# A change to a kernel

A Trainium2 kernel in raw Bass. Each change is traced through the code before it is run; then its result is given, and at the end why.

## The inputs

From the reference program:

~~~python
D_MODEL = 1024
BATCH = 1
SEQ = 512
DEPTH = 2
HEAD_DIM = 64
GROUP_HEADS = 4
GROUP_WIDTH = GROUP_HEADS * HEAD_DIM
N_GROUPS = 4
MIX_WIDTH = N_GROUPS * GROUP_WIDTH
BLOCK = 128
NEG_INF = -1e30
FOX_H = GROUP_HEADS
FOX_BIAS_INIT = 3.0
MLA_H = GROUP_HEADS
MLA_Q_RANK = D_MODEL // 4
MLA_KV_RANK = D_MODEL // 8
MLA_NOPE = HEAD_DIM
MLA_ROPE = HEAD_DIM // 2
MLA_V = HEAD_DIM
ROPE_THETA = 10000.0
SB_H = GROUP_HEADS
SWA_H = GROUP_HEADS
SWA_KV_H = 2
WINDOW = 128
D_FF = ((8 * D_MODEL + 767) // 768) * 256
ALPHA = (2.0 * DEPTH) ** 0.25
BETA = (8.0 * DEPTH) ** -0.25
SPLIT_SIZES = (
    FOX_H * HEAD_DIM, FOX_H * HEAD_DIM, FOX_H * HEAD_DIM, FOX_H,
    MLA_Q_RANK, MLA_KV_RANK, MLA_ROPE,
    SB_H * HEAD_DIM, SB_H * HEAD_DIM, SB_H * HEAD_DIM,
    SWA_H * HEAD_DIM, SWA_KV_H * HEAD_DIM, SWA_KV_H * HEAD_DIM,
)
IN_WIDTH = sum(SPLIT_SIZES)
MIX_WIDTH_2 = D_MODEL
DA_WIDTH = MIX_WIDTH_2 // 2
SC_WIDTH = MIX_WIDTH_2 // 4
DA_HEAD_DIM = 64
Q_BLOCK = 128
def setup_inputs(seed=0):
    out = dict(first_inputs(seed))
    for name, value in second_inputs(seed + 1).items():
        if name != "x":
            out[name + "_2"] = value
    return out
def setup_inputs(seed=0):
    import zlib
    import numpy as np
    out = dict(_drawn_inputs(seed))
    spreads = {}
    factors = {'fox_b_f': 26.392,
     'mla_g_q': 8.0,
     'mla_g_kv': 4.183,
     'swa_sinks': 3.68,
     'mix_g': 2.832,
     'ffn1_norm_2': 4.28,
     'lam_k1_2': 5.857,
     'lam_k2_2': 8.0,
     'subln_gain_2': 20.45,
     'lru_conv_b_2': 13.626,
     'lru_ba_2': 170.939,
     'lru_bx_2': 64.0,
     'ffn2_norm_2': 6.345,
     'final_norm_2': 21.102,
     'mix_norm_2': 3.077,
     'lru_wa_2': 3.109}
    for name, (base, spread) in spreads.items():
        noise = np.random.default_rng([zlib.crc32(name.encode()), seed]).standard_normal(out[name].shape)
        drawn = base * np.exp(spread * noise) if base else spread * noise
        out[name] = __import__('jax').numpy.asarray(drawn.astype(out[name].dtype))
    for name, factor in factors.items():
        out[name] = (out[name] * factor).astype(out[name].dtype)
    return out
~~~

## The kernel

This version passes the check below. Parts that the changes do not touch are left out, as marked.

~~~python
from contextlib import ExitStack, contextmanager
import math
import numpy as np
import concourse.bass as bass
from concourse import mybir
F32 = mybir.dt.float32
F32R = mybir.dt.float32r
ALU = mybir.AluOpType
ACT = mybir.ActivationFunctionType
AX = mybir.AxisListType
P = 128
D = 1024
S = 512
DEPTH = 2
HD = 64
DC = D // P
TT = S // P
FF = 2816
FC = FF // P
# ... lines 20 to 23 left out
SLOTS = 4
UNIT = 8 * P
# ... lines 26 to 33 left out
C2 = dict(ffn1=0, mix=8, ffn2=16, sc_w=24, lru_w=30, lru_b=38, ba=40, bx=42, lam=44, subln=46,
          final=47, lq1=55, lk1=56, lq2=57, lk2=58)
# ... lines 36 to 40 left out
LN_HALVED = dict(ln1=DC - 2, ln2=DC - 1)
LN_SOURCE = dict(ln1=("wo",), ln2=("ffn", "down"))
def ln_parts(tag):
    first = LN_HALVED[tag]
# ... lines 45 to 52 left out
GROUP_ITEMS = 2 * TT
# ... lines 54 to 59 stand in the diff
    item = item_at(n)
# ... lines 61 to 63 left out
def turned_at(i):
    return i * (i + 1) // 2
def group_at(n, behind):
    g, at = divmod(n - GROUP_ITEMS - behind, GROUP_ITEMS)
# ... lines 68 to 71 left out
        lo, hi = max(m * T5W, bank * S), min((m + 1) * T5W, (bank + 1) * S)
# ... lines 73 to 101 left out
        for key in mine:
# ... lines 103 to 106 left out
    def done(self, key, n=1):
        assert key not in self.events, (self.name, key)
        self.total += n
        self.events[key] = [self.total, {}]
        self.open[-1].append(key)
        self.counts.found[self.name] = self.events
        return self.sem, n
    def number(self, key, rounds=None):
# ... lines 115 to 117 left out
        value, loops = known[self.name][key]
# ... lines 119 to 122 left out
    def after(self, key, rounds=None):
        return self.sem, self.number(key, rounds)
# ... lines 125 to 130 left out
        (start, _), (later, loops) = known[self.name][first], known[self.name][again]
        name, _, i = self.counts.loops[-1]
# ... lines 133 to 135 left out
    def slot(self, key, depth):
        if not self.counts.known:
            return 0
        value, loops = self.counts.known[self.name][key]
        assert all(each % depth == 0 for each, _ in loops.values()), (self.name, key, loops)
        return (value - self.credit - 1) % depth
def build(nc, t, known):
    counts = Counts(known)
    loop = counts.loop
    with ExitStack() as ctx:
        def sb(name, shape, dt=F32):
            return ctx.enter_context(nc.sbuf_tensor(name, shape, dt))
        def overlay(*entries):
            with ExitStack() as scope:
                return [scope.enter_context(nc.sbuf_tensor(*entry)) for entry in entries]
        counts.signals = []
        def signal(name, credit=0):
            s = Signal(counts, ctx.enter_context(nc.semaphore(name)), name, credit)
            counts.signals.append(s)
            return s
        resid = sb("resid", [P, DC, S])
# ... lines 157 to 159 left out
        ident = sb("ident", [P, P])
# ... lines 161 to 163 left out
        ones = sb("ones", [P, P])
        zero = sb("zero", [P, 2])
        par1 = sb("par1", [P, N1])
        par2 = sb("par2", [P, N2 + 2])
        small = sb("small", [P, 128])
        cum = sb("cum", [4, S])
        sb("to_line", [P, 8])
        scale_by, diag = overlay(("scale_by", [P, S], F32), ("diag", [P, 4 * TT, P], F32))
        aug_k, aug_q = overlay(("aug_k", [P, S], F32R), ("aug_q", [P, 4, S], F32R))
        ln_shift, ln_sum, ln_squares, ln_square = overlay(
# ... lines 174 to 183 stand in the diff
         lat_hi, lat_lo) = overlay(
# ... lines 185 to 189 left out
        _, probs, probs_t = overlay(("kept_through_attention", [P, 30, S], F32), ("probs", [P, 8, S], F32),
# ... lines 191 to 205 stand in the diff
            ("bucket_r", [P, T5W], F32R), ("t5_row", [P, 8, T5W], F32))
# ... lines 207 to 209 left out
        bank_s = [ctx.enter_context(nc.psum_tensor(f"bank_s{i}", [P, S], F32)) for i in range(4)]
        stat_bank = bank_s[3]
# ... lines 212 to 216 left out
        rel_in = signal("rel_in")
# ... lines 218 to 223 stand in the diff
        hi_split = signal("hi_split")
        w_split = signal("w_split", SLOTS)
        w_used = signal("w_used", SLOTS)
        sums = signal("sums")
        scores_ready = signal("scores_ready")
        turned = signal("turned")
        a_read = signal("a_read", 2)
        s_read = signal("s_read", 4)
        x_hi = signal("x_hi")
        squared = signal("squared")
        rooted = signal("rooted")
# ... lines 235 to 237 left out
        v_read = signal("v_read", 2)
        x_lo = signal("x_lo")
        value = signal("value")
        centered = signal("centered")
        scaled = signal("scaled")
        diag_ready = signal("diag_ready")
# ... lines 244 to 247 left out
        dve_step = signal("dve_step")
# ... lines 249 to 271 left out
                    pool.wait_ge(w_used.sem, w_split.before(("unit", u))[1])
                    pool.tensor_tensor(zero[:, 1:2], zero[:, 0:1], zero[:, 0:1], ALU.add)
                    pool.tensor_copy(w_hi[:, u, :], raw[:, u, :]).then_inc(*hi_split.done(("unit", u)))
# ... lines 275 to 278 left out
        def _(pe):
            def a_bank(key):
                pe.wait_ge(*a_read.before(key))
                return bank_a[a_read.slot(key, 2)]
            def v_bank(key):
                pe.wait_ge(*v_read.before(key))
                return bank_v[v_read.slot(key, 2)]
# ... lines 286 to 288 left out
            def unit(key):
                pe.wait_ge(w_split.sem, w_used.number(key))
                return w_used.slot(key, SLOTS)
            def mm3(out, lhs_hi, lhs_lo, rhs_hi, rhs_lo, first, last):
                pe.matmul(out, lhs_hi, rhs_hi, start=first, stop=False)
                pe.matmul(out, lhs_hi, rhs_lo, start=False, stop=False)
                return pe.matmul(out, lhs_lo, rhs_hi, start=False, stop=last)
            def w_tile(u, k, n=P):
                return w_hi[:, u, k * n:(k + 1) * n], w_lo[:, u, k * n:(k + 1) * n]
# ... lines 298 to 305 left out
            def is_split(tag):
                return lambda c: x_lo.after((tag, c))
# ... lines 308 to 321 left out
            def token_sums(key, source, n=0, bank=stat_bank):
                for tile in range(TT):
                    mm = pe.matmul(bank[:, n + tile:n + tile + 1], source[:, tile * P:(tile + 1) * P],
                                   ones[:, 0:1], start=True, stop=True, skip_group_check=True)
                mm.then_inc(*sums.done(key))
            def spread(tag, groups=1, diagonal=diag):
                for g in range(groups):
                    pe.wait_ge(*diag_ready.after((tag, g)))
                    pe.matmul(bank_s[g][:, :], ones[:, :], diagonal[:, g * TT:(g + 1) * TT, :], start=True, stop=True
                              ).then_inc(*sums.done((tag, "spread", g)))
# ... lines 332 to 334 left out
            def early_sums(tag, ready, source):
                pe.wait_ge(*ready)
                token_sums((tag, "sum"), source, 0, a_bank(tag))
# ... lines 338 to 425 left out
            def turn(key, source, n):
                pe.wait_ge(*probs_ready.after(key))
                b = a_bank(key)
# ... lines 429 to 453 stand in the diff
                values_of = dict(fox=lambda j, h: fox_v[:, j, half(h)], mla=lambda j, h: mla_v[:, j, half(h)],
                                 stick=lambda j, h: sw_v[:, j, half(h)],
                                 swa=lambda j, h: sw_v[:, j, 256 + h // 2 * HD:256 + (h // 2 + 1) * HD])[tag]
                for h in PAIRS[tag][p]:
                    pe.wait_ge(*a_read.after((tag, h, TT - 1)))
# ... lines 459 to 546 left out
            def attention():
                scores = dict(fox=fox_scores, mla=mla_scores, stick=stick_scores, swa=swa_scores)
                for n in range(len(STREAM) + TURN_LAG + 1):
# ... lines 550 to 558 left out
                    if item_at(m):
                        tag, p, i = item_at(m)
                        for k, h in enumerate(PAIRS[tag][p]):
# ... lines 562 to 571 stand in the diff
                    n, cut = (i + 1) * P, slice(i * P, (i + 1) * P)
                    lo = max(i - 1, 0) * P
                    banks = s_banks([("diff", h, i, m) for m in range(2)])
                    for m, b in enumerate(banks):
                        pe.matmul(b[:, 0:n], mix2[half(m), h, cut], da_k[half(m), h, 0:n], start=True, stop=True)
                    for m, b in enumerate(banks):
                        pe.matmul(b[:, lo:n], ident_r[:, :], t5_hi[:, 2 * h + m, 256 - (n - lo):256],
                                  start=False, stop=True, skip_group_check=True)
# ... lines 580 to 589 stand in the diff
            pe.wait_ge(*dve_step.after("rel_lo"))
# ... lines 591 to 644 left out
            with loop(pe, "layer2", DEPTH):
# ... lines 646 to 653 left out
                for n in range(2):
# ... lines 655 to 690 stand in the diff
        @block.scalar
        def _(act):
            def a_bank(key):
                return bank_a[a_read.slot(key, 2)]
            def split_hi(tag, c, source, dest=xn_hi):
                act.activation(dest[:, c, :], source, ACT.Copy).then_inc(*x_hi.done((tag, c)))
            def split_hi_half(tag, c, s, source):
                act.activation(xn_hi[:, c, HALVES[s]], source, ACT.Copy).then_inc(*x_hi.done((tag, c, s)))
            def square(key, source, out):
                act.activation(out, source, ACT.Square).then_inc(*squared.done(key))
            def root(tag, groups):
                act.wait_ge(*dve_step.after((tag, "var")))
                act.activation(small[:, 16:16 + groups * TT], small[:, 0:groups * TT], ACT.Sqrt
                               ).then_inc(*rooted.done(tag))
            def copy_bank(key, ready, out, rows=slice(0, P), n=S, func=ACT.Copy, **kw):
                act.wait_ge(*ready.after(key))
                act.activation(out, a_bank(key)[rows, 0:n], func, **kw).then_inc(*a_read.done(key))
            def apply_norm(tag, groups, per, dest):
                for c in range(groups * per):
                    last = c % per == per - 1
                    act.wait_ge(*(scaled if last else value).after((tag, c)))
                    split_hi(tag, c, work[:, c % 4, :], dest)
# ... lines 713 to 716 left out
            def keep_sums(key, g):
                act.wait_ge(*sums.after((key, "sum")))
                act.activation(small[:, g * TT:(g + 1) * TT], a_bank(key)[:, 0:TT], ACT.Copy).then_inc(*a_read.done(key))
# ... lines 720 to 785 left out
            def exp_item(key, slot, n, item):
                act.wait_ge(*row_max.after(key))
# ... lines 788 to 802 stand in the diff
                tag, p, i = item_at(m)
                lo, n = first_block(tag, i), i + 1 - first_block(tag, i)
# ... lines 805 to 918 left out
            act.wait_ge(*par2_in.after("first"))
            act.wait_ge(*x_lo.after(("ln2", DC - 1, 1)))
            gained("first", C2["ffn1"], lambda c: None)
            with loop(act, "layer2", DEPTH) as l:
# ... lines 923 to 929 stand in the diff
                    copy_bank(("lg", n), w_used, lru_g[:, n, :])
                for n in range(2):
                    copy_bank(("scc", n), w_used, sc_c[:, n, :])
# ... lines 933 to 940 stand in the diff
                act.activation(small[:, 96:98], lam, ACT.Abs).then_inc(*act_step.done("lam_abs"))
                act.wait_ge(*act_step.after("lam_abs"))
# ... lines 943 to 950 stand in the diff
                                  bias=par2[:, C2[column] + c:C2[column] + c + 1])
                act.wait_ge(*a_read.after(("gate", "i", 1)))
                act.wait_ge(*dve_step.after("s8"))
                for c in range(2):
                    act.activation(lru_a[:, c, :], gate_r[:, c, :], ACT.Exp, scale=small[:, 104 + c:105 + c]
                                   ).then_inc(*act_step.done(("lru_a", c)))
                    act.activation(gate_r[:, c, :], gate_r[:, c, :], ACT.Tanh, scale=small[:, 102 + c:103 + c]
                                   ).then_inc(*act_step.done(("tanh", c)))
                for c in range(2):
                    act.wait_ge(*dve_step.after(("mult2", c)))
                    act.activation(gate_r[:, c, :], gate_r[:, c, :], ACT.Sqrt).then_inc(*act_step.done(("mult", c)))
# ... lines 962 to 988 stand in the diff
                ffn_scaled("ffn2", "rms3")
                act.wait_ge(*par2_in.after("next"))
                gained("next", C2["ffn1"], lambda c: act.wait_ge(*v_read.after(("ffn2", "down", c))))
            root("final", 1)
        @block.vector
        def _(dve):
            def v_bank(key):
                return bank_v[v_read.slot(key, 2)]
            def step(ins, key):
                ins.then_inc(*dve_step.done(key))
                dve.wait_ge(*dve_step.after(key))
            def split_lo(tag, c, source, hi=xn_hi, lo=xn_lo):
                dve.wait_ge(*x_hi.after((tag, c)))
                dve.tensor_tensor(lo[:, c, :], source, hi[:, c, :].bitcast(F32), ALU.subtract
                                  ).then_inc(*x_lo.done((tag, c)))
# ... lines 1004 to 1014 left out
            def inverse_root(tag, groups, n, eps, source=stat_bank):
                dve.tensor_scalar(small[:, 0:groups * TT], source[:, 0:groups * TT], 1.0 / n, eps,
                                  ALU.mult, ALU.add).then_inc(*dve_step.done((tag, "var")))
                inverse(tag, groups)
# ... lines 1019 to 1058 left out
            def times_factor(out, signalled, ready, source=None):
                dve.wait_ge(*ready)
                dve.tensor_tensor(out, out if source is None else source, scale_by[:, :], ALU.mult).then_inc(*signalled)
# ... lines 1062 to 1123 left out
                dve.tensor_tensor(work[:, 3, :], resid[:, 0, :], resid[:, 1, :], ALU.add).then_inc(*added.done((tag, "first")))
# ... lines 1125 to 1363 left out
            with loop(dve, "layer2", DEPTH):
# ... lines 1365 to 1376 left out
                for c in range(2):
# ... lines 1378 to 1380 left out
                    for d in (1, 2, 3):
                        ins = dve.scalar_tensor_tensor(out=xr[:, c, d:S], in0=lru_x[:, c, 0:S - d], scalar=w(3 - d),
                                                       in1=xr[:, c, d:S], op0=ALU.mult, op1=ALU.add)
                        step(ins, ("lconv", c, d) if d < 3 else ("xr", c))
                for n in range(2):
                    key = ("scx", n)
                    times_factor(sc_c[:, n, :], dve_step.done(("scc", n)), a_read.after(("scc", n)))
                    times_factor(sc_x[:, n, :], v_read.done(key), w_used.after(key), v_bank(key)[:, :])
# ... lines 1389 to 1404 stand in the diff
                dve.wait_ge(*act_step.after("lam_exp"))
# ... lines 1406 to 1420 left out
                dve.tensor_scalar(small[:, 126:127], small[:, 68:69], par2[:, N2:N2 + 1], None, ALU.subtract
# ... lines 1422 to 1432 stand in the diff
                    step(dve.tensor_scalar(lru_x[:, c, :], gate_r[:, c, :], 1.0, None, ALU.add), ("t1", c))
# ... lines 1434 to 1439 stand in the diff
                    step(dve.tensor_tensor(xr[:, c, :], xr[:, c, :], gate_r[:, c, :], ALU.mult), ("b", c))
# ... lines 1441 to 1443 left out
                    dve.tensor_tensor(mix2[:, 6 + c, :], lru_x[:, c, :], lru_g[:, c, :], ALU.mult
                                      ).then_inc(*dve_step.done(("mix2", 6 + c)))
                for tile in (1, 3):
# ... lines 1447 to 1453 stand in the diff
                            key, k = ("diff", h, i, m), 32 + 2 * (n % 8) + m
# ... lines 1455 to 1457 left out
                    if 1 <= n <= len(heads):
                        h, i = heads[n - 1]
                        w, k, slot = (i + 1) * P, 2 * ((n - 1) % 8), (n - 1) % 4 * 2
                        dve.wait_ge(*s_read.after(("diff", h, i, 1)))
# ... lines 1462 to 1465 left out
                                               None, ALU.mult), ("p0", h, i))
# ... lines 1467 to 1485 stand in the diff
                dve.wait_ge(*par2_in.after("next"))
                down("ffn2", lambda c: gained_lo("next", C2["ffn1"], c))
            factor("final")
            for c in range(DC):
                dve.scalar_tensor_tensor(out=resid[:, c, :], in0=resid[:, c, :], scalar=col(par2, C2, "final", c),
                                         in1=scale_by[:, :], op0=ALU.mult, op1=ALU.mult).then_inc(*scaled.done(("final", c)))
# ... lines 1492 to 1494 left out
def _proj_units(w):
    return [_cols_unit(w[:, c:c + P]) for c in range(0, w.shape[1], P)]
def _row_units(w):
    per = UNIT // w.shape[1]
    return [w[n * per * P:(n + 1) * per * P].reshape(per, P, -1).transpose(1, 0, 2).reshape(P, UNIT)
            for n in range(DC // per)]
# ... lines 1501 to 1508 left out
def _units(a):
# ... lines 1510 to 1516 left out
        first = np.zeros((D, P), np.float32)
# ... lines 1518 to 1536 left out
        out += _proj_units(wo) + _ffn_units(a["w_gate"][l], a["w_up"][l], a["w_down"][l])
# ... lines 1538 to 1546 stand in the diff
    return np.stack(out).reshape(UNITS // SLOTS, SLOTS, P, UNIT)
def _parameters(a):
    pairs = [0, 2, 1, 3]
    par1 = np.zeros((DEPTH, P, N1), np.float32)
    par2 = np.zeros((DEPTH + 1, P, N2 + 2), np.float32)
    lru_w = np.zeros((DEPTH, P, 4, P), np.float32)
# ... lines 1553 to 1582 left out
    par2[DEPTH] = par2[DEPTH - 1]
    return par1, par2, lru_w
def _tables():
    at = np.arange(P)
# ... lines 1587 to 1605 left out
    return dict(ident=np.eye(P, dtype=f32), mask=causal, strict=strict,
                bucket_of=bucket_of, rope=np.ascontiguousarray(rope), alibi=np.ascontiguousarray(alibi))
def arrays(inputs):
    a = {k: np.asarray(v) for k, v in inputs.items()}
    par1, par2, lru_w = _parameters(a)
# ... lines 1611 to 1613 left out
def program(nc, ins):
    t = {name: nc.dram_tensor(f"in_{name}", a.shape, F32, kind="ExternalInput").ap() for name, a in ins.items()}
    t["out"] = nc.dram_tensor("out_0", (P, DC, S), F32, kind="ExternalOutput").ap()
    rows = nc.dram_tensor("t5_rows", (8, P, T5W), F32, kind="Internal")
# ... lines 1618 to 1623 left out
    ins = arrays(inputs)
# ... lines 1625 to 1633 left out
~~~

## The check

Each version is built for the chip and then run in the instruction-level simulator with its race detector on. The run must end, and the outputs must be finite and agree with the reference within bounds. A version can fail by a data race, a semaphore race, a deadlock, NaN or inf, wrong values, a read of memory that it has not written, or a refusal by the build. The simulator fills memory that was never written with NaN and refuses most reads of bytes that still belong to an earlier tile.

## Change 1, to the kernel above

~~~diff
--- before.py
+++ after.py
@@ -54,6 +54,22 @@
 FILLERS = (("sq", 0), ("sq", 1), ("sk", 0), ("sk", 1), ("sv", 0), ("sv", 1), ("sv", 2), ("sv", 3),
            ("wq", 0), ("wq", 1), "wk")
 OUT_CHUNK = dict(fox=0, mla=2, stick=4, swa=6)
+DIFF_ITEMS = [(h, i) for h in range(4) for i in range(TT)]
+DIFF_LAG = 2
+DIFF_FILLERS = ((("k2", 1), 0, 2), (("q2", 2), 2, 4), (("k2", 2), 4, 6), (("q2", 3), 6, 8), (("k2", 3), 8, 10),
+                (("scb", 0), 10, 13), (("scb", 1), 13, 16))
+OPEN_ENDS = 3
+EARLY_CHUNKS = ((6, 7), (4, 5))
+def diff_filler_chunks(n):
+    for key, begin, end in DIFF_FILLERS:
+        if begin <= n < end:
+            at = [DC * k // (end - begin) for k in range(end - begin + 1)]
+            return key, range(at[n - begin], at[n - begin + 1])
+    return None, ()
+def diff_filler_ended(n):
+    return next((key for key, _, end in DIFF_FILLERS if end == n), None)
+def head_ending_at(n):
+    return DIFF_ITEMS[n][0] if 0 <= n < len(DIFF_ITEMS) and DIFF_ITEMS[n][1] == TT - 1 else None
 def item_at(n):
     return STREAM[n] if 0 <= n < len(STREAM) else None
 def pair_ending_at(n):
@@ -174,10 +190,10 @@
             ("ln_shift", [P, S], F32), ("ln_sum", [P, S], F32), ("ln_squares", [P, S], F32),
             ("ln_square", [P, 2, S], F32))
         tails, = overlay(("tails", [P, 4, S], F32))
+        _, t5_lo = overlay(("factor_kept", [P, S], F32), ("t5_lo", [P, 8, 256], F32R))
         sb("place_of_factors", [P, 5 * S])
         work = sb("work", [P, 4, S])
         xn_hi, xn_lo = overlay(("xn_hi", [P, DC, S], F32R), ("xn_lo", [P, DC, S], F32R))
-        probs2_t, probs2 = overlay(("probs2_t", [P, 2, TT, S], F32), ("probs2", [P, 8, S], F32))
         sb("place_of_xn", [P, 2 * DC * S])
         h_hi, h_lo = overlay(("h_hi", [P, FC, S], F32R), ("h_lo", [P, FC, S], F32R))
         (qmix, fox_k, fox_v, sb_k, sw_v, swa_k, mla_q, mla_k, mla_v, alibi, cq, rope,
@@ -191,15 +207,19 @@
                                     ("probs_t", [P, 2, turned_at(TT), P], F32))
         lat_diag = qmix[:, 4:6, :].rearrange("p c (t k) -> p (c t) k", k=P)
         group_squares = fox_k
-        (mix2, da_k, da_v, sc_c, sc_x, sc_b, lru_x, lru_g, xr, gate_r, gate_i, lru_a, lru_w, t5_hi, t5_lo) = overlay(
-            ("mix2", [P, DC, S], F32), ("da_k", [P, 4, S], F32), ("da_v", [P, TT, S], F32),
-            ("sc_c", [P, 2, S], F32), ("sc_x", [P, 2, S], F32), ("sc_b", [P, 2, S], F32),
-            ("lru_x", [P, 2, S], F32), ("lru_g", [P, 2, S], F32), ("xr", [P, 2, S], F32),
-            ("gate_r", [P, 2, S], F32), ("gate_i", [P, 2, S], F32), ("lru_a", [P, 2, S], F32),
-            ("lru_w", [P, 4, P], F32), ("t5_hi", [P, 8, 256], F32R),
-            ("t5_lo", [P, 8, 256], F32R))
-        _, mix_hi, mix_lo = overlay(("mix2_again", [P, DC, S], F32), ("mix_hi", [P, DC, S], F32R),
-                                    ("mix_lo", [P, DC, S], F32R))
+        mix2, mix_hi, mix_lo_place, probs2, probs2_t, t5_hi, gate_i = overlay(
+            ("mix2", [P, DC, S], F32), ("mix_hi", [P, DC, S], F32R), ("mix_lo", [P, DC, S], F32R),
+            ("probs2", [P, 8, S], F32), ("probs2_t", [P, 2, turned_at(TT), P], F32), ("t5_hi", [P, 8, 256], F32R),
+            ("gate_i", [P, 2, S], F32))
+        _, da_k, _, da_v, _, sc_c, sc_x, lru_x, lru_g, xr, gate_r, _, _, mix_lo_heads = overlay(
+            ("mix2_again", [P, DC, S], F32), ("da_k", [P, 4, S], F32), ("mix_hi_late", [P, 4, S], F32),
+            ("da_v", [P, TT, S], F32), ("mix_lo_late", [P, 4, S], F32), ("sc_c", [P, 2, S], F32),
+            ("sc_x", [P, 2, S], F32), ("lru_x", [P, 2, S], F32), ("lru_g", [P, 2, S], F32), ("xr", [P, 2, S], F32),
+            ("gate_r", [P, 2, S], F32), ("gap", [P, S], F32), ("t5_hi_again", [P, 8, 256], F32),
+            ("mix_lo_heads", [P, 3, S], F32R))
+        lru_a, lru_w = work[:, 0:2, :], work[:, 2, :].rearrange("p (m k) -> p m k", k=P)
+        def mix_lo_of(c):
+            return mix_lo_heads[:, c, :] if c < 3 else mix_lo_place[:, c, :]
         bucket_of, rel, rel_far, rel_rows, rel_hi, rel_lo, bucket_r, t5_row = overlay(
             ("bucket_of", [P, T5W], F32), ("rel", [P, 8], F32), ("rel_far", [P, 8], F32),
             ("rel_rows", [P, 8, P], F32), ("rel_hi", [P, 8, P], F32R), ("rel_lo", [P, 8, P], F32R),
@@ -218,6 +238,7 @@
         x_in = [signal(f"x_in{c}") for c in range(DC)]
         par_in = signal("par_in")
         par2_in = signal("par2_in")
+        lru_in = signal("lru_in")
         t5_out = signal("t5_out")
         out_done = signal("out_done")
         fills = signal("fills")
@@ -429,25 +450,7 @@
                 for j in range(n):
                     mm = pe.transpose(b[:, j * P:(j + 1) * P], source[:, j * P:(j + 1) * P], ident[:, :])
                 mm.then_inc(*turned.done(key))
-            def attend(items, scores, turn_item, finish, extra=None):
-                lag = 3
-                for n in range(len(items) + lag + 1):
-                    if n < len(items):
-                        scores(items[n])
-                    if lag <= n < len(items) + lag:
-                        turn_item(n - lag)
-                    if n > lag and items[n - lag - 1][1] == TT - 1:
-                        finish(items[n - lag - 1][0])
-                    if extra:
-                        extra(n)
-            heads = [(h, i) for h in range(4) for i in range(TT)]
-            def values(tag, h, v, pt):
-                pe.wait_ge(*a_read.after((tag, h, TT - 1)))
-                b = v_bank((tag, "out", h))
-                for j in range(TT):
-                    mm = pe.matmul(b[:, j * P:S], v(j, h), pt[:, h % 2, j, j * P:S],
-                                   start=(j == 0), stop=True, skip_group_check=True)
-                mm.then_inc(*sums.done((tag, "out", h)))
+            heads = DIFF_ITEMS
             def half(n):
                 return slice(n * HD, (n + 1) * HD)
             def pair_values(tag, p):
@@ -562,10 +565,6 @@
                             turn((tag, h, i), probs[:, (2 * m + k) % 8, :], i + 1 - first_block(tag, i))
                     if group_at(n, 5):
                         early_sums(group_at(n, 5), added.after((group_at(n, 5), "squares")), group_squares[:, 0, :])
-            def head_sums(n):
-                h = n // 4 - 2
-                if n % 4 == 1 and h in (0, 1):
-                    early_sums(("subln", h), squared.after(("subln", h)), work[:, h, :])
             def diff():
                 def scores(item):
                     h, i = item
@@ -580,10 +579,84 @@
                         pe.matmul(b[:, lo:n], ident_r[:, :], t5_lo[:, 2 * h + m, 256 - (n - lo):256],
                                   start=False, stop=True, skip_group_check=True
                                   ).then_inc(*scores_ready.done(("diff", h, i, m)))
-                attend(heads, scores,
-                       lambda n: turn(("diff", *heads[n]), probs2[:, n % 4 * 2, :], heads[n][1] + 1),
-                       lambda h: values("diff", h, lambda j, h: da_v[:, j, h * P:(h + 1) * P], probs2_t),
-                       lambda n: head_sums(n))
+                def head_values(h):
+                    pe.wait_ge(*a_read.after(("diff", h, TT - 1)))
+                    b = v_bank(("diff", "out", h))
+                    for i in range(TT):
+                        for j in range(i + 1):
+                            mm = pe.matmul(b[:, i * P:(i + 1) * P], da_v[:, j, h * P:(h + 1) * P],
+                                           probs2_t[:, h % 2, turned_at(i) + j, :], start=(j == 0), stop=(j == i),
+                                           skip_group_check=True)
+                    mm.then_inc(*sums.done(("diff", "out", h)))
+                def filler(n):
+                    key, chunks = diff_filler_chunks(n)
+                    if key is None:
+                        return
+                    if 0 in chunks:
+                        filler_bank[key] = v_bank(key)
+                    u = unit(key) if 0 in chunks else w_used.slot(key, SLOTS)
+                    for c in chunks:
+                        mm = mm3(filler_bank[key][:, :], *w_tile(u, c), xn_hi[:, c, :], xn_lo[:, c, :], c == 0, c == DC - 1)
+                    if DC - 1 in chunks:
+                        mm.then_inc(*w_used.done(key))
+                banks = {}
+                def end_chunks(c, ks):
+                    u = w_used.slot(("wout", c), SLOTS)
+                    for k in ks:
+                        if c == 0:
+                            pe.wait_ge(*x_lo.after(("subln", k)))
+                        mm = mm3(banks[c][:, :], *w_tile(u, k), mix_hi[:, k, :], mix_lo_of(k), k == EARLY_CHUNKS[0][0], k == 3)
+                    return mm
+                def open_end(c):
+                    unit(("wout", c))
+                    banks[c] = stat_bank if c == 2 else v_bank(("wout", c))
+                def head_row(h):
+                    pe.wait_ge(*diag_ready.after(("headrow", h)))
+                    if h == 3:
+                        pe.wait_ge(*value.after(("subln", 0)))
+                    pe.matmul(bank_s[h % 3][:, :], ones[:, :], diag[:, h * TT:(h + 1) * TT, :], start=True, stop=True
+                              ).then_inc(*sums.done(("headrow", h)))
+                ready = {0: a_read.after(("v2", 2)), 1: v_read.after(("k2", 1)), 2: v_read.after(("k2", 2)),
+                         3: v_read.after(("k2", 3))}
+                for n in range(len(heads) + DIFF_LAG + 1):
+                    if n < len(heads):
+                        h, i = heads[n]
+                        if i == 0:
+                            pe.wait_ge(*ready[h])
+                        scores(heads[n])
+                    if head_ending_at(n - DIFF_LAG - 1) is not None:
+                        head_values(head_ending_at(n - DIFF_LAG - 1))
+                    filler(n)
+                    if DIFF_LAG <= n < len(heads) + DIFF_LAG:
+                        m = n - DIFF_LAG
+                        turn(("diff", *heads[m]), probs2[:, m % 4 * 2, :], heads[m][1] + 1)
+                    h = n // 4 - 2
+                    if n % 4 == 0 and h >= 0:
+                        early_sums(("subln", h), squared.after(("subln", h)), work[:, h, :])
+                    if n == len(heads):
+                        open_end(0)
+                    if n in (len(heads), len(heads) + 1):
+                        end_chunks(0, EARLY_CHUNKS[n - len(heads)])
+                for h in range(3):
+                    if h == 0:
+                        pe.wait_ge(*s_read.after(("diff", 3, TT - 1, 1)))
+                    head_row(h)
+                open_end(1)
+                end_chunks(1, EARLY_CHUNKS[0] + EARLY_CHUNKS[1])
+                early_sums(("subln", 3), squared.after(("subln", 3)), work[:, 3, :])
+                end_chunks(0, range(3))
+                end_chunks(1, range(3))
+                head_row(3)
+                open_end(2)
+                end_chunks(2, EARLY_CHUNKS[0] + EARLY_CHUNKS[1] + (0, 1, 2))
+                for c in range(OPEN_ENDS):
+                    end_chunks(c, (3,)).then_inc(*w_used.done(("wout", c)))
+                for c in range(OPEN_ENDS, DC):
+                    u = unit(("wout", c))
+                    b = v_bank(("wout", c))
+                    for k in range(DC):
+                        mm = mm3(b[:, :], *w_tile(u, k), mix_hi[:, k, :], mix_lo_of(k), k == 0, k == DC - 1)
+                    mm.then_inc(*w_used.done(("wout", c)))
             pe.sem_inc(w_used.sem, SLOTS)
             pe.wait_ge(*fills.after("ones"))
             pe.wait_ge(*rel_in.after("bucket_of"))
@@ -655,36 +728,28 @@
                     project(("scc", n), a_bank)
                 for n in range(2):
                     project(("scx", n), v_bank)
-                for n in range(2):
-                    project(("scb", n), a_bank)
+                for c in range(2):
+                    pe.wait_ge(*lru_in.after("lru_w"))
+                    pe.wait_ge(*dve_step.after(("xr", c)))
+                    for m, name in enumerate("ri"):
+                        b = a_bank(("gate", name, c))
+                        pe.matmul(b[:, :], lru_w[:, 2 * m + c, :], xr[:, c, :], start=True, stop=True
+                                  ).then_inc(*sums.done(("gate", name, c)))
                 pe.wait_ge(*dve_step.after("lam_products"))
                 pe.matmul(stat_bank[:, 0:2], ones[0:HD, :], small[0:HD, 64:66], start=True, stop=True
                           ).then_inc(*sums.done("lam_sums"))
-                for n in range(4):
-                    project(("q2", n), a_bank)
-                pe.wait_ge(*par_in.after("tables2"))
-                for n in range(4):
-                    if n % 2 == 0:
-                        c = n // 2
-                        pe.wait_ge(*dve_step.after(("xr", c)))
-                        for m, name in enumerate("ri"):
-                            b = a_bank(("gate", name, c))
-                            pe.matmul(b[:, :], lru_w[:, 2 * m + c, :], xr[:, c, :], start=True, stop=True
-                                      ).then_inc(*sums.done(("gate", name, c)))
-                    project(("k2", n), v_bank)
+                project(("q2", 0), v_bank)
+                project(("k2", 0), v_bank)
                 project_rows("v2", 4, S)
                 for n in range(2):
                     unit(("pad", n))
                     pe.matmul(stat_bank[:, 2:4], ones[:, :], ones[:, 0:2], start=True, stop=True
                               ).then_inc(*w_used.done(("pad", n)))
-                pe.wait_ge(*dve_step.after(("q2", 3)))
+                project(("q2", 1), v_bank)
+                pe.wait_ge(*v_read.after(("k2", 0)))
+                pe.wait_ge(*v_read.after(("v2", 3)))
+                pe.wait_ge(*dve_step.after("t5_lo"))
                 diff()
-                for h in (2, 3):
-                    pe.wait_ge(*squared.after(("subln", h)))
-                    token_sums((("subln", h), "sum"), work[:, h, :], h * TT)
-                spread("subln", 4)
-                for c in range(DC):
-                    project(("wout", c), v_bank, is_split("subln") if c == 0 else None, mix_hi, mix_lo)
                 ffn("ffn2", is_split("rms3"), ("rms3", None))
             square_sums("final", added.after(("next", DC - 1)))
             spread("final")
@@ -788,15 +853,14 @@
                 b = bank_s[s_read.slot(key, 4)]
                 act.activation(slot[:, 0:n], b[:, 0:n], ACT.Exp, bias=small[:, 32 + item:33 + item],
                                accum_out=small[:, 64 + item:65 + item]).then_inc(*s_read.done(key))
-            def keep_turned(tag, n, pt, blocks):
-                h, i = heads[n]
-                key = (tag, h, i)
+            def keep_turned(n):
+                h, i = DIFF_ITEMS[n]
+                key = ("diff", h, i)
                 if i == 0 and h >= 2:
-                    act.wait_ge(*sums.after((tag, "out", h - 2)))
+                    act.wait_ge(*sums.after(("diff", "out", h - 2)))
                 act.wait_ge(*turned.after(key))
-                lo = i + 1 - blocks
-                act.activation(pt[:, h % 2, lo:i + 1, i * P:(i + 1) * P],
-                               a_bank(key)[:, 0:blocks * P].rearrange("p (j q) -> p j q", q=P), ACT.Copy
+                act.activation(probs2_t[:, h % 2, turned_at(i):turned_at(i) + i + 1, :],
+                               a_bank(key)[:, 0:(i + 1) * P].rearrange("p (j q) -> p j q", q=P), ACT.Copy
                                ).then_inc(*a_read.done(key))
             heads = [(h, i) for h in range(4) for i in range(TT)]
             def keep_pair(m):
@@ -923,7 +987,7 @@
                 ffn_scaled("ffn1", "rms1")
                 gained("rms2", C2["mix"], lambda c: act.wait_ge(*v_read.after(("ffn1", "down", c))))
                 root("rms2", 1)
-                act.dma_start(lru_w[:, :, :], t["lru_w"][l]).then_inc(*par_in.done("lru_w", 16))
+                act.dma_start(lru_w[:, :, :], t["lru_w"][l]).then_inc(*lru_in.done("lru_w", 16))
                 t5 = da_v[:, :, :].rearrange("p t c -> p (t c)").rearrange("p (m k) -> p m k", k=256)
                 act.dma_start(t5, t["t5_skewed"]).then_inc(*par_in.done("tables2", 16))
                 for n in range(2):
@@ -933,8 +997,6 @@
                 for n in range(2):
                     act.wait_ge(*value.after(("lg", n)))
                     act.activation(lru_g[:, n, :], lru_g[:, n, :], ACT.Gelu_apprx_tanh).then_inc(*act_step.done(("gelu", n)))
-                for n in range(2):
-                    copy_bank(("scb", n), w_used, sc_b[:, n, :])
                 act.wait_ge(*par_in.after("tables2"))
                 act.activation(t5_hi[:, :, :], t5, ACT.Copy).then_inc(*act_step.done("t5_hi"))
                 lam = par2[:, C2["lam"]:C2["lam"] + 2]
@@ -943,8 +1005,6 @@
                 act.activation(small[:, 98:100], small[:, 96:98], ACT.Exp, scale=-1.0).then_inc(*act_step.done("lam_exp"))
                 act.wait_ge(*sums.after("lam_sums"))
                 act.activation(small[:, 66:68], stat_bank[:, 0:2], ACT.Exp).then_inc(*act_step.done("lam_sums"))
-                for n in range(4):
-                    copy_bank(("q2", n), w_used, mix2[:, n, :])
                 for c in range(2):
                     for name, dest, column in (("r", gate_r, "ba"), ("i", gate_i, "bx")):
                         copy_bank(("gate", name, c), sums, dest[:, c, :], func=ACT.Sigmoid,
@@ -962,27 +1022,44 @@
                 act.wait_ge(*dve_step.after("t5_lo"))
                 for tile in (0, 2):
                     copy_bank(("v2", tile), sums, da_v[:, tile, :], scale=small[:, tile:tile + 1])
-                for n in range(len(heads) + 3):
+                def subln_square(h):
+                    act.wait_ge(*v_read.after(("diff", "out", h)))
+                    square(("subln", h), mix2[:, h, :], work[:, h, :])
+                def head_root(first, n):
+                    cols = slice(first * TT, (first + n) * TT)
+                    act.wait_ge(*dve_step.after(("headvar", first)))
+                    act.activation(small[:, 16 + cols.start:16 + cols.stop], small[:, cols], ACT.Sqrt
+                                   ).then_inc(*rooted.done(("head", first)))
+                def head_hi(h):
+                    act.wait_ge(*value.after(("subln", h)))
+                    split_hi("subln", h, work[:, h, :], mix_hi)
+                for n in range(len(heads) + DIFF_LAG):
                     if n < len(heads):
                         h, i = heads[n]
                         for m in range(2):
                             exp_item(("diff", h, i, m), probs2[:, n % 4 * 2 + m, :], (i + 1) * P, 2 * (n % 8) + m)
-                    if n >= 3:
-                        keep_turned("diff", n - 3, probs2_t, heads[n - 3][1] + 1)
+                    if n >= DIFF_LAG:
+                        keep_turned(n - DIFF_LAG)
+                    if n in (2, 3):
+                        act.wait_ge(*dve_step.after(("mix2", n + 4)))
+                        split_hi("subln", n + 4, mix2[:, n + 4, :], mix_hi)
+                    if n in (14, 17):
+                        c = {14: 4, 17: 5}[n]
+                        act.wait_ge(*v_read.after(("scb", c - 4)))
+                        split_hi("subln", c, mix2[:, c, :], mix_hi)
+                    if head_ending_at(n - DIFF_LAG - 2) is not None:
+                        subln_square(head_ending_at(n - DIFF_LAG - 2))
                     h = n // 4 - 2
-                    if h in (0, 1) and n % 4 == 0:
-                        act.wait_ge(*v_read.after(("diff", "out", h)))
-                        square(("subln", h), mix2[:, h, :], work[:, h, :])
-                    if h in (0, 1) and n % 4 == 1:
+                    if n % 4 == 0 and h >= 0:
                         keep_sums(("subln", h), h)
-                for h in (2, 3):
-                    act.wait_ge(*v_read.after(("diff", "out", h)))
-                    square(("subln", h), mix2[:, h, :], work[:, h, :])
-                root("subln", 4)
-                apply_norm("subln", 4, 1, mix_hi)
-                for c in range(4, DC):
-                    act.wait_ge(*dve_step.after(("mix2", c)))
-                    split_hi("subln", c, mix2[:, c, :], mix_hi)
+                    if n == len(heads):
+                        head_root(0, 3)
+                subln_square(3)
+                for h in range(3):
+                    head_hi(h)
+                keep_sums(("subln", 3), 3)
+                head_root(3, 1)
+                head_hi(3)
                 gained("rms3", C2["ffn2"], lambda c: act.wait_ge(*v_read.after(("wout", c))))
                 act.wait_ge(*x_lo.after(("rms3", DC - 1)))
                 act.dma_start(par2[:, :], t["par2"][l + 1]).then_inc(*par2_in.done("next", 16))
@@ -1389,16 +1466,6 @@
                     dve.wait_ge(*dve_step.after(("scc", n)))
                     dve.wait_ge(*v_read.after(key))
                     step(dve.tensor_tensor(sc_x[:, n, :], sc_c[:, n, :], sc_x[:, n, :], ALU.mult), ("sc", n))
-                for c in range(2):
-                    w = lambda k: par2[:, C2["sc_w"] + 2 * k + c:C2["sc_w"] + 2 * k + c + 1]
-                    step(dve.tensor_scalar(sc_c[:, c, :], sc_x[:, c, :], w(2), None, ALU.mult), ("conv", c, 0))
-                    for d in (1, 2):
-                        step(dve.scalar_tensor_tensor(out=sc_c[:, c, d:S], in0=sc_x[:, c, 0:S - d], scalar=w(2 - d),
-                                                      in1=sc_c[:, c, d:S], op0=ALU.mult, op1=ALU.add), ("conv", c, d))
-                    times_factor(sc_b[:, c, :], dve_step.done(("scb", c)), a_read.after(("scb", c)))
-                    dve.wait_ge(*dve_step.after(("scb", c)))
-                    dve.tensor_tensor(mix2[:, 4 + c, :], sc_c[:, c, :], sc_b[:, c, :], ALU.mult
-                                      ).then_inc(*dve_step.done(("mix2", 4 + c)))
                 dve.wait_ge(*act_step.after("t5_hi"))
                 t5 = da_v[:, :, :].rearrange("p t c -> p (t c)").rearrange("p (m k) -> p m k", k=256)
                 dve.tensor_tensor(t5_lo[:, :, :], t5, t5_hi[:, :, :].bitcast(F32), ALU.subtract).then_inc(*dve_step.done("t5_lo"))
@@ -1422,11 +1489,11 @@
                                   ).then_inc(*dve_step.done("neg_lam"))
                 step(dve.tensor_scalar(small[:, 127:128], col(par2, C2, "subln"), par2[:, N2 + 1:N2 + 2], None, ALU.mult),
                      "subln")
-                for n in range(4):
-                    dve.wait_ge(*a_read.after(("q2", n)))
-                    dve.scalar_tensor_tensor(out=mix2[:, n, :], in0=mix2[:, n, :], scalar=HD ** -0.5, in1=scale_by[:, :],
-                                             op0=ALU.mult, op1=ALU.mult).then_inc(*dve_step.done(("q2", n)))
-                for n in range(4):
+                def keep_q(n):
+                    dve.wait_ge(*w_used.after(("q2", n)))
+                    dve.scalar_tensor_tensor(out=mix2[:, n, :], in0=v_bank(("q2", n))[:, :], scalar=HD ** -0.5,
+                                             in1=scale_by[:, :], op0=ALU.mult, op1=ALU.mult).then_inc(*v_read.done(("q2", n)))
+                def keep_k(n):
                     times_factor(da_k[:, n, :], v_read.done(("k2", n)), w_used.after(("k2", n)), v_bank(("k2", n))[:, :])
                 for c in range(2):
                     dve.wait_ge(*act_step.after(("tanh", c)))
@@ -1434,6 +1501,8 @@
                     step(dve.reciprocal(lru_x[:, c, :], lru_x[:, c, :]), ("t2", c))
                     step(dve.scalar_tensor_tensor(out=gate_r[:, c, :], in0=gate_r[:, c, :], scalar=2.0,
                                                   in1=lru_x[:, c, :], op0=ALU.mult, op1=ALU.mult), ("mult2", c))
+                keep_q(0)
+                keep_k(0)
                 for c in range(2):
                     step(dve.tensor_tensor(xr[:, c, :], xr[:, c, :], gate_i[:, c, :], ALU.mult), ("ix", c))
                     dve.wait_ge(*act_step.after(("mult", c)))
@@ -1447,7 +1516,52 @@
                     dve.wait_ge(*(sums.after(("v2", 1)) if tile == 1 else w_used.after(("v2", "unit", 3))))
                     dve.tensor_scalar(da_v[:, tile, :], v_bank(("v2", tile))[:, :], small[:, tile:tile + 1], None, ALU.mult
                                       ).then_inc(*v_read.done(("v2", tile)))
-                for n in range(len(heads) + 5):
+                def short_conv(c):
+                    w = lambda k: par2[:, C2["sc_w"] + 2 * k + c:C2["sc_w"] + 2 * k + c + 1]
+                    step(dve.tensor_scalar(sc_c[:, c, :], sc_x[:, c, :], w(2), None, ALU.mult), ("conv", c, 0))
+                    for d in (1, 2):
+                        step(dve.scalar_tensor_tensor(out=sc_c[:, c, d:S], in0=sc_x[:, c, 0:S - d], scalar=w(2 - d),
+                                                      in1=sc_c[:, c, d:S], op0=ALU.mult, op1=ALU.add), ("conv", c, d))
+                    step(dve.tensor_tensor(mix2[:, 4 + c, :], sc_c[:, c, :], scale_by[:, :], ALU.mult), ("conv", c))
+                def keep_diff_filler(key):
+                    name, n = key
+                    if name == "q2":
+                        keep_q(n)
+                    elif name == "k2":
+                        keep_k(n)
+                    else:
+                        dve.wait_ge(*w_used.after(key))
+                        dve.tensor_tensor(mix2[:, 4 + n, :], v_bank(key)[:, :], mix2[:, 4 + n, :], ALU.mult
+                                          ).then_inc(*v_read.done(key))
+                def late_lo(c):
+                    dve.wait_ge(*x_hi.after(("subln", c)))
+                    dve.tensor_tensor(mix_lo_of(c), mix2[:, c, :], mix_hi[:, c, :].bitcast(F32), ALU.subtract
+                                      ).then_inc(*x_lo.done(("subln", c)))
+                def head_variance(first, n):
+                    cols = slice(first * TT, (first + n) * TT)
+                    dve.wait_ge(*a_read.after(("subln", first + n - 1)))
+                    dve.tensor_scalar(small[:, cols], small[:, cols], 1.0 / P, 1e-5, ALU.mult, ALU.add
+                                      ).then_inc(*dve_step.done(("headvar", first)))
+                def head_diagonals(first, n):
+                    cols = slice(first * TT, (first + n) * TT)
+                    dve.wait_ge(*rooted.after(("head", first)))
+                    step(dve.reciprocal(small[:, cols], small[:, 16 + cols.start:16 + cols.stop]), ("headrstd", first))
+                    for h in range(first, first + n):
+                        for j in range(h * TT, (h + 1) * TT):
+                            ins = dve.tensor_scalar(diag[:, j, :], ident[:, :], small[:, j:j + 1], None, ALU.mult)
+                        ins.then_inc(*diag_ready.done(("headrow", h)))
+                def head_apply(h):
+                    dve.wait_ge(*sums.after(("headrow", h)))
+                    dve.scalar_tensor_tensor(out=work[:, h, :], in0=mix2[:, h, :], scalar=small[:, 127:128],
+                                             in1=bank_s[h % 3][:, :], op0=ALU.mult, op1=ALU.mult).then_inc(*value.done(("subln", h)))
+                def head_lo(h):
+                    dve.wait_ge(*x_hi.after(("subln", h)))
+                    dve.tensor_tensor(mix_lo_of(h), work[:, h, :], mix_hi[:, h, :].bitcast(F32), ALU.subtract
+                                      ).then_inc(*x_lo.done(("subln", h)))
+                keep_q(1)
+                for n in range(len(heads) + DIFF_LAG + 2):
+                    if diff_filler_ended(n):
+                        keep_diff_filler(diff_filler_ended(n))
                     if n < len(heads):
                         h, i = heads[n]
                         for m in range(2):
@@ -1467,19 +1581,32 @@
                         dve.scalar_tensor_tensor(out=probs2[:, slot, 0:w], in0=probs2[:, slot + 1, 0:w],
                                                  scalar=small[:, 97 + k:98 + k], in1=probs2[:, slot, 0:w],
                                                  op0=ALU.mult, op1=ALU.add).then_inc(*probs_ready.done(("diff", h, i)))
-                    if n >= 5 and heads[n - 5][1] == TT - 1:
-                        h = heads[n - 5][0]
+                    h = head_ending_at(n - DIFF_LAG - 2)
+                    if h is not None:
                         keep(("diff", "out", h), sums, mix2[:, h, :])
-                dve.wait_ge(*a_read.after(("subln", 1)))
-                dve.wait_ge(*sums.after((("subln", 3), "sum")))
-                step(dve.tensor_copy(small[:, 2 * TT:4 * TT], stat_bank[:, 2 * TT:4 * TT]), ("subln", "sums"))
-                inverse_root("subln", 4, P, 1e-5, small)
-                apply_norm("subln", 4, 1, lambda c: mix2[:, c, :], lambda c: small[:, 127:128], mix_hi, mix_lo)
-                for c in range(4, DC):
-                    split_lo("subln", c, mix2[:, c, :], mix_hi, mix_lo)
+                    if n in (3, 5):
+                        short_conv((n - 3) // 2)
+                    if n in (4, 6):
+                        late_lo(6 + (n - 4) // 2)
+                    if n == 15:
+                        late_lo(4)
+                    if n == len(heads):
+                        head_variance(0, 3)
+                    if n == len(heads) + 1:
+                        head_diagonals(0, 3)
+                        late_lo(5)
+                for h in range(3):
+                    head_apply(h)
+                for h in range(3):
+                    head_lo(h)
+                head_variance(3, 1)
+                head_diagonals(3, 1)
+                head_apply(3)
+                head_lo(3)
                 for c in range(DC):
                     dve.wait_ge(*w_used.after(("wout", c)))
-                    dve.tensor_tensor(resid[:, c, :], resid[:, c, :], v_bank(("wout", c))[:, :], ALU.add
+                    b = stat_bank if c == 2 else v_bank(("wout", c))
+                    dve.tensor_tensor(resid[:, c, :], resid[:, c, :], b[:, :], ALU.add
                                       ).then_inc(*v_read.done(("wout", c)))
                     gained_lo("rms3", C2["ffn2"], c)
                 ffn_scaled("ffn2", "rms3")
@@ -1538,9 +1665,11 @@
     for l in range(DEPTH):
         q, k, v, b, c, x, lx, lg = np.split(a["w_in_2"][l], [512, 1024, 1536, 1792, 2048, 2304, 2560], axis=1)
         out += _ffn_units(a["ffn1_gate_2"][l], a["ffn1_up_2"][l], a["ffn1_down_2"][l])
-        for w in (lg, lx, c, x, b, q, k):
+        for w in (lg, lx, c, x):
             out += _proj_units(w)
-        out += _row_units(v) + [np.zeros((P, UNIT), np.float32)] * 2
+        q, k = _proj_units(q), _proj_units(k)
+        out += [q[0], k[0]] + _row_units(v) + [np.zeros((P, UNIT), np.float32)] * 2
+        out += [q[1], k[1], q[2], k[2], q[3], k[3]] + _proj_units(b)
         out += _proj_units(a["w_out_2"][l])
         out += _ffn_units(a["ffn2_gate_2"][l], a["ffn2_up_2"][l], a["ffn2_down_2"][l])
     assert len(out) == UNITS
~~~

### Trace

1. The hunks in order.
 - Constants: `DIFF_ITEMS`, `DIFF_LAG = 2`, filler tables and helpers are added.
 - SBUF: `t5_lo` moves beside the factor. `probs2`, `probs2_t`, `t5_hi` and `gate_i` join `mix2`, `mix_hi` and `mix_lo_place` in one overlay. A second overlay from the same base holds `da_k`, `da_v`, `sc_c`, `sc_x`, `lru_x`, `lru_g`, `xr`, `gate_r` and `mix_lo_heads`. `lru_a` and `lru_w` move into `work`.
 - Semaphores: `lru_in` is added.
 - PE: `attend`, `values` and `head_sums` go. `diff()` gains fillers, `head_values`, `head_row`, early output chunks and `stat_bank` for output 2. Gates come before q2/k2.
 - ACT: the `scb` and `q2` copies go. `keep_turned` packs blocks. Functions for the heads' squares, roots and splits are added.
 - DVE: the short convolution moves into the diff loop. `keep_q`, `keep_k`, `late_lo` and the head functions are added.
 - Host: weight units are reordered.

2. Do the host units match PE order? Host: lg, lx, c, x, q0, k0, v rows, two pads, q1, k1, q2, k2, q3, k3, b0, b1, output. PE: `scc`, `scx`, `("q2", 0)`, `("k2", 0)`, `project_rows("v2", 4, S)`, the pads, `("q2", 1)`, then fillers k1, q2, k2, q3, k3, scb0, scb1. The count is unchanged: q and k give 4 each and b gives 2. The orders agree.

3. Could the V banks deadlock, since DVE keeps in another order than PE claims? PE claims `scb1` at n = 13 and out 2 at n = 14 (`head_ending_at(11)`). DVE keeps `scb0` at 13, out 2 at 15 and `scb1` at 16. Call their increments k-1, k and k+1. `scb1` takes scb0's bank and needs only scb0 kept, which DVE does at the start of n = 13, after PE's n = 12 chunk. Out 2 takes the other bank and needs out 1 kept, done at n = 11. No cycle appears. Earlier keeps (k2 2 at 6, out 0 at 7, q2 3 at 8, k2 3 at 10, out 1 at 11) follow PE's order.

4. Are the K and Q operands there in time? PE waits `ready[1]`, the keep of k2 1, before item 4; DVE performs it at n = 2. k2 2 is kept at n = 6 for item 8, and k2 3 at n = 10 for item 12. Each matching q2 keep comes earlier on DVE. These waits close.

5. The overlay layout, in units of S fp32 columns (2048 bytes):
 - First: `mix2` 0-8, `mix_hi` 8-16, `mix_lo` 16-24, `probs2` 24-32, `probs2_t` 2*10*128 = 2560 columns = 5 units at 32-37, `t5_hi` 37-41, `gate_i` 41-43.
 - Second: mix2_again 0-8, `da_k` 8-12, mix_hi_late 12-16, `da_v` 16-20, mix_lo_late 20-24, `sc_c` 24-26, `sc_x` 26-28, `lru_x` 28-30, `lru_g` 30-32, `xr` 32-34, `gate_r` 34-36, gap 36-37, t5_hi_again 37-41, `mix_lo_heads` 41-44.
 - Both end within the 44 units of `h_hi` plus `h_lo`. The shared `t5_hi` position at 37 confirms the count.
 - So `probs2` slots 0,1 are `sc_c[0]`, `sc_c[1]`. Slots 2,3 are `sc_x[0]`, `sc_x[1]`. Slots 4,5 are `lru_x` and 6,7 are `lru_g`.

6. Are `lru_x` and `lru_g` dead before slots 4 to 7 are written? Their last read is `dve.tensor_tensor(mix2[:, 6 + c, :], lru_x[:, c, :], lru_g[:, c, :], ALU.mult`, before DVE's diff loop. The exponentials start with `act.wait_ge(*row_max.after(key))`, which DVE raises inside that loop. Those slots are safe.

7. Are `sc_c` and `sc_x` dead too? No: `if n in (3, 5): short_conv((n - 3) // 2)` puts their use inside the loop. ACT runs `exp_item(("diff", h, i, m), probs2[:, n % 4 * 2 + m, :], (i + 1) * P, ...)`.
 - n = 0: slots 0,1, columns 0-127.
 - n = 1, item (0,1): slots 2,3, columns 0-255, overwriting half of `sc_x[0]` and `sc_x[1]`.
 - DVE at n = 2 waits for `s_read` of item 1 and rewrites slot 2 with the combined probabilities.
 - DVE at n = 3 reads `sc_x[:, 0, :]` in `("conv", 0, 0)`. Columns 0-255 now hold attention probabilities instead of the product from step `("sc", 0)`. Nothing printed saves that product elsewhere. These values are wrong on every schedule, yet finite.

8. Is the n = 3 conflict ordered? `short_conv(0)` writes slot 0. PE's `turn` of item 0 read it at n = 2, and DVE has already needed item 3's scores, issued later on PE, whose matmuls complete in order. ACT next writes slots 0 and 2 for items 4 and 5, behind later row maxima. This part is corrupt but ordered.

9. The n = 5 trip: DVE first makes `row_max` of item 5, whose slots are 5 % 4 * 2 = 2 and 3. It then waits for `s_read` of item 4 only, finishes item 4, and calls `short_conv(1)`, which reads `sc_x[:, 1, :]`, slot 3, several times. ACT is released by `row_max` of item 5, m = 1, to write `probs2[:, 3, 0:256]`. Item 5's `s_read` is not awaited by DVE until n = 6. No `step` wait inside the convolution concerns ACT. ACT's write and DVE's reads therefore have no order in either direction: a data race.

10. Remaining places, briefly. `late_lo(6)` and `late_lo(7)` write units 22 and 23, which are free. `mix_lo_heads` covers `gate_i`, last read in `("ix", c)`. `mix_hi[0..3]` covers `da_k`, and is written only after head rows that follow all scores. `mix_lo_of(3)` is `da_v` tile 3, written after head 3's values. `gate_r` and `xr` die before `probs2_t` is filled.

11. Weighing: the overlap of `probs2` with `sc_x` is certain. It gives corrupted convolution outputs, and an unordered ACT write against DVE reads at n = 5, which a race detector meets if the run gets there. The forecast is a data race first, with wrong values behind it.

Verdict before the run: it fails with a data race (chance of passing: 4 in 100).

### Result

The version deadlocked.

~~~text
DeadlockException: Deadlock detected!
simulate(): machine quiescent with 14 timeline(s) still parked — deadlock:
  Core 0: ACT waits for PE, PE waits for ACT.
  The program has branches, so an instruction said to be still to come may never run.
  Core 0: ACT is stuck at I-8591 (Activation, kernel.py:1007): sums (Sem123) is 120 and must be >= 123. PE I-3780 (Matmult, kernel.py:345) adds 1 on each pass of its loop, and PE is stuck in that loop at I-5018; 39 more instructions would add to it.
  Core 0: PE is stuck at I-5018 (Matmult, kernel.py:736): a_read (Sem126) is 238 and must be >= 239. ACT I-8393 (Activation, kernel.py:841) adds 1 on each pass of its loop, and ACT is stuck in that loop at I-8591; 37 more instructions would add to it.
  Core 0: DVE is stuck at I-11419 (TensorTensor, kernel.py:1487): act_step (Sem133) i
~~~

## Trying a fix

ACT at line 1007 waits for `"lam_sums"`: `sums` is 120 and needs 123. PE stands at line 736, the third gate matmul, with `a_read` at 238 and 239 needed. Two gates gave 119 and 120; two more and lam_sums would give 123. Two A banks make `("gate", "r", 1)` wait for ACT's copy of `("gate", "r", 0)`, which ACT issues after its lam_sums read. The change moved four gates ahead of PE's lam_sums matmul. DVE's message is cut; it likely waits for ACT's lam_sums. A repair must give lam_sums before the third gate; moving it ahead of all gates keeps ACT's order. Steps 7 and 9 found another fault, still waiting: `sc_x` lies under `probs2`. It and `sc_c` need columns idle through n = 5.

~~~diff
--- before.py
+++ after.py
@@ -212,8 +212,9 @@
             ("probs2", [P, 8, S], F32), ("probs2_t", [P, 2, turned_at(TT), P], F32), ("t5_hi", [P, 8, 256], F32R),
             ("gate_i", [P, 2, S], F32))
-        _, da_k, _, da_v, _, sc_c, sc_x, lru_x, lru_g, xr, gate_r, _, _, mix_lo_heads = overlay(
-            ("mix2_again", [P, DC, S], F32), ("da_k", [P, 4, S], F32), ("mix_hi_late", [P, 4, S], F32),
-            ("da_v", [P, TT, S], F32), ("mix_lo_late", [P, 4, S], F32), ("sc_c", [P, 2, S], F32),
-            ("sc_x", [P, 2, S], F32), ("lru_x", [P, 2, S], F32), ("lru_g", [P, 2, S], F32), ("xr", [P, 2, S], F32),
+        _, da_k, sc_x, _, da_v, sc_c, _, _, lru_x, lru_g, xr, gate_r, _, _, mix_lo_heads = overlay(
+            ("mix2_again", [P, DC, S], F32), ("da_k", [P, 4, S], F32), ("sc_x", [P, 2, S], F32),
+            ("mix_hi_late", [P, 2, S], F32), ("da_v", [P, TT, S], F32), ("sc_c", [P, 2, S], F32),
+            ("mix_lo_late", [P, 2, S], F32), ("probs2_early", [P, 4, S], F32),
+            ("lru_x", [P, 2, S], F32), ("lru_g", [P, 2, S], F32), ("xr", [P, 2, S], F32),
             ("gate_r", [P, 2, S], F32), ("gap", [P, S], F32), ("t5_hi_again", [P, 8, 256], F32),
             ("mix_lo_heads", [P, 3, S], F32R))
@@ -729,4 +730,7 @@
                 for n in range(2):
                     project(("scx", n), v_bank)
+                pe.wait_ge(*dve_step.after("lam_products"))
+                pe.matmul(stat_bank[:, 0:2], ones[0:HD, :], small[0:HD, 64:66], start=True, stop=True
+                          ).then_inc(*sums.done("lam_sums"))
                 for c in range(2):
                     pe.wait_ge(*lru_in.after("lru_w"))
@@ -736,7 +740,4 @@
                         pe.matmul(b[:, :], lru_w[:, 2 * m + c, :], xr[:, c, :], start=True, stop=True
                                   ).then_inc(*sums.done(("gate", name, c)))
-                pe.wait_ge(*dve_step.after("lam_products"))
-                pe.matmul(stat_bank[:, 0:2], ones[0:HD, :], small[0:HD, 64:66], start=True, stop=True
-                          ).then_inc(*sums.done("lam_sums"))
                 project(("q2", 0), v_bank)
                 project(("k2", 0), v_bank)
~~~

PE now gives lam_sums before any gate, so ACT can reach the gate copies; the third gate's wait also orders the pad matmuls behind ACT's `stat_bank` read. `sc_x` takes units 12-14 and `sc_c` 20-22, under chunks 4 and 5 of `mix_hi` and `mix_lo`, first written from n = 14, after both convolutions. The other places and the 44-unit total stay. The remaining risk is a fault in the late part of the loop, never yet reached, or in left-out uses of `work`. Chance of passing: 68 in 100.

The patched version passed the check.

The run confirms that the cycle is gone and nothing behind it fails; neither hunk ran alone and no chip ran it. The patch cures and keeps the change. "A repair must give lam_sums before the third gate" is false: ACT's gate copies could go ahead of its lam_sums wait. DVE's wait was guessed at a left-out line. DVE's `"lam_products"` step, for which PE now waits ahead of the gates, is left out too; that it needs no gate is shown by the run, and by the passing version before the change, where PE waited for it ahead of the gates.

## Why change 1 failed

The code sets the rule: each queue runs its waits in order, so a bank's reader may not wait, ahead of releasing the bank, for work queued behind the claim that needs it. Before the change PE issued `"lam_sums"` ahead of every gate, and `probs2` lay in the `xn_lo` place, clear of `sc_x`. A chip would hang too: these are real semaphore waits, and the Trainium skill's page on debugging hangs lists unsatisfiable waits as a cause.

The trace in hindsight. Step 1 recorded "Gates come before q2/k2", but no step followed it. Step 3 asked about deadlock for the V banks only and left the A banks unvisited. Four gate claims on two banks, set beside ACT's printed `act.wait_ge(*sums.after("lam_sums"))` ahead of the gate copies, would have shown the cycle.

Step 11 ranked the race first, though the gates come before the differential loop, so the run never got that far. The fault of steps 7 and 9 holds by the code, but no run showed it. The patched version lacks it: `sc_x` lies at units 12 and 13, next written by the `mix_hi` splits at n = 14 and 17, after both convolutions.

Step 7 answers that `sc_c` is not dead either, which is false of its contents. Step 8 has the order right, but what it calls corrupt is so through `sc_x` in slot 2, not through slot 0. `sc_c` is only scratch there: `("conv", c, 0)` rewrites it whole before any read, and at n = 3 the old probabilities of slot 0 have been used. Only `sc_x` carries a product into the loop.

To carry over. When a change moves matmuls that claim rotating PSUM banks ahead of another signal from the same queue, walk the reader's queue to the first bank release and check that no wait before it needs a signal now issued after the claim that blocks.
